# A change to a kernel

A Trainium2 kernel in raw Bass. Each change is traced through the code before it is run; then its result is given, and at the end why.

## The inputs

From the reference program:

~~~python
D_MODEL = 1024
BATCH = 1
SEQ = 512
DEPTH = 1
CHUNK = 64
Q_BLOCK = 128
CONV_DIM = D_MODEL // 2
CONV_WIDTH = 3
N_HEADS = 8
NOPE_DIM = 64
ROPE_DIM = 32
V_DIM = 64
Q_LORA = 384
KV_LORA = 256
ROPE_THETA = 10000.0
D_FF = 2816
PLE_DIM = 256
EPS = 1e-6
QK_DIM = NOPE_DIM + ROPE_DIM
SPLIT_SIZES = (CONV_DIM, CONV_DIM, CONV_DIM, Q_LORA, KV_LORA, ROPE_DIM, D_MODEL, D_MODEL)
N_IN = CONV_DIM * 3 + Q_LORA + KV_LORA + ROPE_DIM + 2 * D_MODEL
DEPTH_2 = 2
N_MIXERS = 3
EXPAND = 2
D_INNER = EXPAND * D_MODEL
GLA_HEADS = 4
GLA_DK = D_MODEL // GLA_HEADS
GLA_DV = D_INNER // GLA_HEADS
GLA_RANK = 16
GLA_GATE_NORM = 16.0
GLA_CHUNK = 64
DSA_HEADS = 16
DSA_HEAD_DIM = D_INNER // DSA_HEADS
IDX_HEADS = 8
IDX_DIM = 64
TOPK_MAX = 256
ATTN_SCALE = DSA_HEAD_DIM ** -0.5
INDEX_SCALE = (IDX_HEADS ** -0.5) * (IDX_DIM ** -0.5)
CONV_WIDTH_2 = 31
ROPE_THETA_2 = 500000.0
DSA_ROT_DIM = DSA_HEAD_DIM // 4
IDX_ROT_DIM = IDX_DIM // 4
ALPHA = (2 * DEPTH_2) ** 0.25
NORM_EPS = 1e-5
def setup_inputs(seed=0):
    out = dict(first_inputs(seed))
    for name, value in second_inputs(seed + 1).items():
        if name != "x":
            out[name + "_2"] = value
    return out
def setup_inputs(seed=0):
    import zlib
    import numpy as np
    out = dict(_drawn_inputs(seed))
    spreads = {}
    factors = {'g_q_lat': 8.0,
     'g_kv_lat': 7.359,
     'b_ffn_conv': 7.149,
     'gla_b_a_2': 7.194,
     'gla_gn_g_2': 8.0}
    for name, (base, spread) in spreads.items():
        noise = np.random.default_rng([zlib.crc32(name.encode()), seed]).standard_normal(out[name].shape)
        drawn = base * np.exp(spread * noise) if base else spread * noise
        out[name] = __import__('jax').numpy.asarray(drawn.astype(out[name].dtype))
    for name, factor in factors.items():
        out[name] = (out[name] * factor).astype(out[name].dtype)
    return out
~~~

## The kernel

This version passes the check below. Parts that the changes do not touch are left out, as marked.

~~~python
import numpy as np
from contextlib import ExitStack
import concourse.bass as bass
from concourse import mybir
F32 = mybir.dt.float32
F32R = mybir.dt.float32r
I32 = mybir.dt.int32
U32 = mybir.dt.uint32
ACT = mybir.ActivationFunctionType
ALU = mybir.AluOpType
P = 128
T = 512
QT = T // P
D = 1024
KD = D // P
CONV = 512
JC = CONV // P
NH, NOPE, ROPE, VD = 8, 64, 32, 64
# ... lines 19 to 24 left out
MLA_SCALE = (NOPE + ROPE) ** -0.5
# ... lines 26 to 39 left out
STAGES = [("lat", 6), ("attn", NH + 3 * JC + 2), ("mix", 3 * KD), ("wo", KD), ("res1", 1),
# ... lines 41 to 45 left out
U0 = {}
_n = 0
for _name, _count in STAGES:
    U0[_name] = _n
# ... lines 50 to 52 left out
RAW = 4
SLOTS = 2
ATTN_UNITS = ["c0", "h0", "c1", "V0", "V1"] + [x for p in range(NH // 2) for x in (
    f"h{2 * p + 1}", f"c{3 * p + 2}", f"c{3 * p + 3}", f"h{2 * p + 2}", f"c{3 * p + 4}")
    if int(x[1:]) < (NH if x[0] == "h" else 3 * JC)]
def attn_unit(name):
    return U0["attn"] + ATTN_UNITS.index(name)
# ... lines 60 to 85 left out
def index_groups():
    parts = ((0, 3), (3, 6), (6, KD))
    pairs = [(q, x) for q in range(1, QT) for x in range(IH)]
    return [(n // 3, *parts[n % 3], pairs[2 * n:2 * n + 2]) for n in range(len(pairs) // 2)]
# ... lines 90 to 126 left out
    def __init__(self, sem, names, n=1):
        self.sem, self.names, self.n = sem, names, n
# ... lines 129 to 132 left out
    def at(self, name, i=0):
        return i * self.per + (self.credit + self.names.index(name) + 1)
# ... lines 135 to 143 left out
def build(nc, ins, out):
    ctx = ExitStack()
    with ctx:
        def sb(name, shape, dt):
            return ctx.enter_context(nc.sbuf_tensor(name, shape, dt))
        def sem(name):
            return ctx.enter_context(nc.semaphore(name))
        raw = sb("raw", [P, RAW, 8 * P], F32)
        w_hi = sb("w_hi", [P, SLOTS, 8, P], F32R)
        w_lo = sb("w_lo", [P, SLOTS, 8, P], F32R)
        op_hi = sb("op_hi", [P, KD, T], F32R)
        op_lo = sb("op_lo", [P, KD, T], F32R)
# ... lines 156 to 167 left out
        ps = [ctx.enter_context(nc.psum_tensor(f"bank{b}", [P, T], F32)) for b in range(8)]
# ... lines 169 to 175 left out
        def pair(at, n, x=r2):
# ... lines 177 to 188 left out
        def by_head(x):
            return x.rearrange("p (a b n) -> p a b n", b=2, n=VD)
# ... lines 191 to 203 left out
        def oz_hi(n):
            return op_hi[:, n] if n < KD else x2_hi[:, n - KD]
        def oz_lo(n):
            return op_lo[:, n] if n < KD else x2_lo[:, n - KD]
# ... lines 208 to 211 left out
        ki_hi, ki_lo = op_hi[:, 4], op_lo[:, 4]
        def qi_both(x):
            return (op_lo if x % 2 else op_hi)[:, x // 2]
        half_rows = (slice(0, ID), slice(ID, 2 * ID))
# ... lines 216 to 228 left out
            return tile
        lat_normal = [ps[b][:, :] for b in (0, 1, 2, 3, 5)]
        mla_probs, dsa_probs = packed(5), packed(7)
        def mla_query_tile(hh):
            return fx[:, 8 if hh else 3, :]
        def later_angle(n):
            return ps[4 + n][:, :]
# ... lines 236 to 242 stand in the diff
        def gla_gated_out(p):
            return (go_hi, go_lo) if p < GH - 1 else (gv_hi, gv_lo)
        def gla_gates(b):
            return fx[:, 3 + b, :]
        ga_spread = fx[:, 5:12, :].rearrange("p k t -> p (k t)")
        def gla_key(b):
            return ga_spread[:, b * GLA_SET:b * GLA_SET + T]
# ... lines 250 to 262 left out
        landed = [sem(f"landed{r}") for r in range(RAW)]
        hi_ready = sem("hi_ready")
        half_hi, half_ready = sem("half_hi"), sem("half_ready")
        split_ready = sem("split_ready")
        unit_done = sem("unit_done")
        gain_in, p_in, pos_in = sem("gain_in"), sem("p_in"), sem("pos_in")
        x_in = [sem(f"x_in{n}") for n in range(KD // 2)]
        x_first = sem("x_first")
# ... lines 271 to 276 stand in the diff
        cleared = sem("cleared")
        S = {}
        def stage(name, n, act, dve, pe):
            S[name] = {"act": Steps(sem(f"act_{name}"), act, n), "dve": Steps(sem(f"dve_{name}"), dve, n),
                       "pe": Steps(sem(f"pe_{name}"), pe, n)}
        M8 = range(KD)
        stage("start", 1,
              [f"{a}{m}" for m in M8 for a in ("hi", "sq")] + ["sqrt", "sin", "abs"],
# ... lines 285 to 288 left out
        stage("lat", 1,
              [f"sq{b}" for b in LB[:4]] + ["sqrt_q", "sq4", "hi0", "hi1", "hi2", "sqrt_kv", "hi3", "hi4", "cos"],
              ["z0", "z1", "z2", "acc1", "acc2", "z3", "quarter", "sin0", "rs_q", "z4", "n0", "n1", "acc4", "n2", "lo0", "lo1", "rs_kv", "lo2"]
# ... lines 292 to 381 left out
        def ln_stage(name):
            stage(name, 1, ["ph0", "ph1", "s2n"] + [f"sq{m}" for m in range(5)] + ["sq5", "e0", "sq6", "e1", "sq7", "e2", "e3", "e4", "sqrt", "e5", "hi0", "e6", "hi1", "e7",
                                                                            "h0", "h1"]
                  + [f"{a}{m}" for m in range(2, KD) for a in ("hi", "h")],
                  ["pl0", "pl1", "y0", "y1", "s1", "y2", "s2", "c0", "c1", "y3", "s3", "v1", "c2", "y4", "s4", "v2", "c3", "y5", "s5", "v3", "c4",
# ... lines 387 to 426 left out
        ORDER = ["start", "lat", "attn", "mix", "wo", "res1", "up0", "rope", "down0", "up1", "down1", "res2",
# ... lines 428 to 444 left out
        def enter(eng, who, name, others=("act", "dve", "pe"), after=None):
# ... lines 446 to 450 left out
            eng.sem_inc(mine.sem, mine.credit)
# ... lines 452 to 457 left out
        def _(sp):
            def load(u, r):
                sp.dma_start(raw[:, r, :], ins["weights"][bass.ds(u, 1)].rearrange("a p n -> (a p) n")).then_inc(landed[r], 16)
            def load_attn(name, r):
# ... lines 462 to 464 left out
                if name[0] == "h":
                    u = U0["attn"] + int(name[1:])
                    sp.dma_start(raw[:, r, 0:3 * P], ins["weights"][u, :, 0:3 * P]).then_inc(landed[r], 16)
                    if int(name[1:]) % 2 == 0:
                        for b in range(2):
                            o = VD * (1 - b)
                            head = ins["weights"][u + b, :, 3 * P:5 * P].rearrange("p (k n) -> p k n", k=2)
                            keys = raw[:, r, 3 * P:5 * P].rearrange("p (k n) -> p k n", k=2)
                            sp.dma_start(keys[:, :, o:o + VD], head[:, :, o:o + VD]).then_inc(keys_in, 16)
                    return
                heads = ins["weights"][U0["attn"]:U0["attn"] + NH].rearrange("(a b) p n -> p b a n", b=2)
                for b in range(2):
                    o = (3 + int(name[1])) * P + b * VD
                    sp.dma_start(raw[:, r, 0:T].rearrange("p (a b n) -> p b a n", b=2, n=VD)[:, b], heads[:, b, :, o:o + VD]).then_inc(v_in[int(name[1])], 16)
            def load_dsa(u, name, r):
# ... lines 480 to 485 left out
                else:
# ... lines 487 to 489 left out
                    sp.dma_start(raw[:, r, :].rearrange("p (a n) -> p a n", a=2),
                                 ins["weights"][first:first + 2, :, o:o + 4 * P].rearrange("a p n -> p a n")).then_inc(landed[r], 16)
            def load_from(u, r):
                sp.dma_start(raw[:, r, :], ins["weights"][u]).then_inc(landed[r], 16)
            def load_rank(u, r):
                sp.dma_start(raw[0:32, r, :], ins["weights"][u, 0:32]).then_inc(landed[r], 16)
                for g in range(1, QT):
                    sp.dma_start(raw[32 * g:32 * g + 32, r, :], ins["weights"][u, 0:32]).then_inc(rank_in, 16)
            def load_index_keys(r):
                keys, weights = U0["idx"] + 2, U0["idx"] + 5
                blocks = raw[:, r, :].rearrange("p (k n) -> p k n", n=P)
                sp.dma_start(blocks[:, :, ID:ID + IH], ins["weights"][weights].rearrange("p (k n) -> p k n", n=P)[:, :, 0:IH]).then_inc(wi_in, 16)
                sp.wait_ge(wi_in, 16)
                sp.dma_start(blocks[:, :, 0:ID], ins["weights"][keys].rearrange("p (k n) -> p k n", n=P)[:, :, 0:ID]).then_inc(landed[r], 16)
# ... lines 504 to 527 left out
            for u in range(RAW, first * RAW):
                sp.wait_ge(split_ready, u - RAW + 1)
# ... lines 530 to 537 left out
            def load_rounds(first, rounds, ahead=2):
                with sp.Fori(first, rounds) as k:
                    for r in range(RAW):
                        sp.wait_ge(split_ready, k * RAW + (r - RAW + 1))
                        load(k * RAW + (r - ahead), r)
            def load_round(k):
                for u in range(k * RAW, (k + 1) * RAW):
                    sp.wait_ge(split_ready, u - RAW + 1)
# ... lines 546 to 558 left out
            for u in range(gla_first * RAW, gla_rounds * RAW):
                sp.wait_ge(split_ready, u - RAW + 1)
                load_gla(GLA_UNITS[u - U0["gla"]], u % RAW)
            load_rounds(gla_rounds, rounds)
            for u in range(rounds * RAW, n):
                sp.wait_ge(split_ready, u - RAW + 1)
# ... lines 565 to 578 left out
        def _(pool):
            values = [attn_unit("V0"), attn_unit("V1")]
            pairs = [attn_unit(f"h{n}") for n in range(0, NH, 2)]
            queries = [attn_unit(f"h{n}") for n in range(1, NH, 2)]
            def missing(u):
                return sum(x % RAW == u % RAW and u > x for x in values)
            convs = [attn_unit(f"c{n}") for n in range(3 * JC)]
            def split_half(u, r):
                s, n = r % SLOTS, sorted(convs).index(u) + 1
                pool.wait_ge(unit_done, u - (SLOTS - 1))
                hi, lo = [w[:, s].rearrange("p k n -> p (k n)")[:, 0:4 * P] for w in (w_hi, w_lo)]
                pool.sem_inc(pool_held, 1)
                pool.tensor_scalar(hi, raw[:, r, 0:4 * P], 1.0, 0.0, ALU.mult, ALU.add).then_inc(half_hi, 1)
                pool.wait_ge(half_hi, n)
                pool.tensor_tensor(lo, raw[:, r, 0:4 * P], hi.bitcast(F32), ALU.subtract).then_inc(half_ready, 1)
            def split(u, r, free, w=8 * P, at=0, done=None):
                s = r % SLOTS
                if free:
                    pool.wait_ge(unit_done, done or u - (SLOTS - 1))
                hi = w_hi[:, s].rearrange("p k n -> p (k n)")[:, at:w]
                lo = w_lo[:, s].rearrange("p k n -> p (k n)")[:, at:w]
                pool.sem_inc(pool_held, 1)
# ... lines 601 to 606 stand in the diff
                pool.sem_inc(pool_held, 1)
                pool.tensor_scalar(hi, x, 1.0, 0.0, ALU.mult, ALU.add).then_inc(hi_ready, 1)
                pool.wait_ge(hi_ready, u + 1)
                pool.tensor_tensor(lo, x, hi.bitcast(F32), ALU.subtract).then_inc(split_ready, 1)
            def split_rank_up(u, r):
                pool.wait_ge(rank_in, 16 * (QT - 1))
                pool.sem_inc(pool_held, 1)
                pool.tensor_scalar(rank_up, raw[:, r, :], 1.0, 0.0, ALU.mult, ALU.add).then_inc(hi_ready, 1)
                pool.wait_ge(hi_ready, u + 1)
                rows = slice(32, 64)
                pool.tensor_tensor(rank_up[rows], raw[rows, r, :], rank_up[rows].bitcast(F32), ALU.subtract).then_inc(split_ready, 1)
                pool.wait_ge(split_ready, u + 1)
            first, rounds = -(-U0["mix"] // RAW), LOADS // RAW
            rank_round = gla_low_unit // RAW
            for u in range(first * RAW):
                r = u % RAW
                if u in values:
                    pool.wait_ge(v_in[values.index(u)], 32)
                    split(u, r, True, T)
                else:
                    pool.wait_ge(landed[r], 16 * (u // RAW + 1 - missing(u)))
                    if u in convs:
# ... lines 629 to 634 stand in the diff
                    for r in range(RAW):
                        pool.wait_ge(landed[r], k * 16 + (16 - 16 * missing(first * RAW + r)))
                        split(k * RAW + r, r, True)
            split_rounds((first, rank_round))
            for u in range(rank_round * RAW, (rank_round + 2) * RAW):
                pool.wait_ge(landed[u % RAW], 16 * (u // RAW + 1 - missing(u)))
                if u == gla_low_unit:
# ... lines 642 to 653 left out
        def _(pe):
# ... lines 655 to 658 left out
            def blocks(o, s, kbs, xh, xl, stop=True, start=True):
                for n, (kb, k) in enumerate(kbs):
                    mm = split_mm(o, w_hi[:, s, kb], w_lo[:, s, kb], xh[:, k], xl[:, k],
                                  start and n == 0, stop and n == len(kbs) - 1)
                return mm
            def unit(u, parity, bank, xh=op_hi, xl=op_lo):
                pe.wait_ge(split_ready, u + 1)
                blocks(ps[bank][:, :], parity, [(k, k) for k in range(8)], xh, xl).then_inc(unit_done, 1)
# ... lines 667 to 683 left out
            def blockwise(u0, before, units=range(4)):
                d = S[before]["dve"]
                for c in units:
                    pe.wait_ge(split_ready, u0 + c + 1)
                    for kk in range(2):
                        k = 2 * c + kk
                        pe.wait_ge(d.sem, d.at(f"lo{k}"))
                        for m in range(4):
                            mm = split_mm(ps[m][:, :], w_hi[:, (u0 + c) % 2, 4 * kk + m], w_lo[:, (u0 + c) % 2, 4 * kk + m],
                                          op_hi[:, k], op_lo[:, k], k == 0, k == KD - 1)
                    mm.then_inc(unit_done, 1)
            a, d, z = enter(pe, "pe", "start")
            blockwise(U0["lat"], "start", range(2))
# ... lines 697 to 699 left out
            blockwise(U0["lat"], "start", range(2, 4))
            a, d, z = enter(pe, "pe", "lat", ())
            u = U0["lat"]
            pe.wait_ge(split_ready, u + 5)
            blocks(ps[5][:, :], 0, [(k, k) for k in range(6)], op_hi, op_lo, stop=False)
            pe.wait_ge(d.sem, d.at("acc2"))
            z.done(row_sum(4, 0, acc), "sum_q")
# ... lines 707 to 720 stand in the diff
                if n >= 3 * JC:
                    mix_gate(n - 3 * JC, first, end)
                    return
                u = attn_unit(f"c{n}")
                if first < 4 < end:
                    conv_unit(n, first, 4)
                    conv_unit(n, 4, end)
                    return
                if first == 4:
                    pe.wait_ge(split_ready, u + 1)
                if first == 0:
                    pe.wait_ge(half_ready, n + 1)
                    if n >= 2:
                        j, part = divmod(n - 2, 3)
                        pe.wait_ge(d.sem, d.at(f"{('ct', 'cc', 'cb')[part]}_{j}"))
                mm = blocks(ps[1 + n % 2][:, :], u % 2, [(k, k) for k in range(first, end)], op_hi, op_lo, end == 8, first == 0)
                if end == 8:
                    mm.then_inc(unit_done, 1)
            def mix_gate(n, first, end):
                u = U0["mix"] + n
                if first == 0:
                    pe.wait_ge(split_ready, u + 1)
# ... lines 743 to 746 left out
                mm = blocks(ps[n][:, :], u % 2, [(k, k) for k in range(first, end)], op_hi, op_lo, end == 8, first == 0)
                if end == 8:
                    mm.then_inc(unit_done, 1)
            def mla_query(n):
                if n >= NH:
                    return
                u = attn_unit(f"h{n}")
                pe.wait_ge(split_ready, u + 1)
# ... lines 755 to 758 left out
                mm = blocks(ps[0][:, :], u % 2, [(k, k) for k in range(3)], qn_hi, qn_lo)
# ... lines 760 to 763 left out
            def mla_keys(n):
# ... lines 765 to 767 left out
                blocks(ps[0][:, :], attn_unit(f"h{n}") % 2, [(3 + k, k) for k in range(2)], kvn_hi, kvn_lo).then_inc(unit_done, 1)
# ... lines 769 to 786 left out
                    mm = pe.transpose(ps[5 + q % 2][:, kt * P:(kt + 1) * P], p[:, kt * P:(kt + 1) * P], ident)
                z.done(mm, f"t{q}_{n}")
            def mla_values(n):
                pe.wait_ge(d.sem, d.at(f"l2_{n}"))
                if n:
                    pe.wait_ge(d.sem, d.at(f"ol_{n - 1}"))
                for kt in range(QT):
                    c = kt * P
# ... lines 795 to 802 stand in the diff
            conv_unit(1, 0, 8)
            pe.wait_ge(lat_d.sem, lat_d.at("kr"))
            for k in range(2):
                u = attn_unit(f"V{k}")
                pe.wait_ge(split_ready, u + 1)
                wh, wl = [w[:, u % 2, 0:4].rearrange("p k n -> p (k n)") for w in (w_hi, w_lo)]
                for t in range(QT):
                    mm = split_mm(ps[3 + t][:, :], kvn_hi[:, k, t * P:(t + 1) * P], kvn_lo[:, k, t * P:(t + 1) * P], wh, wl, k == 0, k == 1)
                mm.then_inc(unit_done, 1)
            for p in range(NH // 2):
# ... lines 813 to 815 left out
                conv_unit(c, 0, 1)
# ... lines 817 to 819 left out
                conv_unit(c, 1, 2)
                mla_score(1, x)
                mla_score(2, x)
                conv_unit(c, 2, 3)
                mla_score(3, x)
                conv_unit(c, 3, 8)
                conv_unit(c + 1, 0, 1)
# ... lines 827 to 830 left out
                conv_unit(c + 1, 1, 4)
                mla_turn(2, x)
                conv_unit(c + 1, 4, 5)
                mla_score(2, y)
                mla_score(3, y)
                conv_unit(c + 1, 5, 7)
                mla_turn(3, x)
                conv_unit(c + 1, 7, 8)
                mla_query(x + 2)
                mla_values(x)
                conv_unit(c + 2, 0, 2)
                mla_turn(1, y)
                conv_unit(c + 2, 2, 3)
                mla_keys(x + 2)
                mla_turn(0, y)
                conv_unit(c + 2, 3, 4)
                mla_turn(3, y)
                conv_unit(c + 2, 4, 5)
                mla_turn(2, y)
                conv_unit(c + 2, 5, 8)
# ... lines 851 to 853 left out
            def mix_out(u, s, m):
                pe.wait_ge(split_ready, u + 1)
                blocks(ps[4 * m + 2][:, :], s, [(k, k) for k in range(4)], ya_hi, ya_lo)
                blocks(ps[4 * m + 3][:, :], s, [(4 + k, k) for k in range(4)], ob_hi, ob_lo).then_inc(unit_done, 1)
# ... lines 858 to 881 left out
            pe.wait_ge(split_ready, u + 1)
            blocks(ps[0][:, :], u % 2, early, mix_hi, mix_lo, stop=False)
            pe.wait_ge(split_ready, u + 2)
            blocks(ps[1][:, :], (u + 1) % 2, early[:4], mix_hi, mix_lo, stop=False)
            pe.wait_ge(mix_d.sem, mix_d.at("lob", mix_last))
            blocks(ps[0][:, :], u % 2, late, mix_hi, mix_lo, start=False).then_inc(unit_done, 1)
            blocks(ps[1][:, :], (u + 1) % 2, early[4:] + late, mix_hi, mix_lo, start=False).then_inc(unit_done, 1)
            for m in range(2, KD):
                u = U0["wo"] + m
                pe.wait_ge(split_ready, u + 1)
# ... lines 892 to 894 left out
            def ple_part(name, m, bank, xh, xl, parts=range(2)):
                z, u = S[name]["pe"], U0[name]
                mm = blocks(ps[bank][:, :], u % 2, [(2 * (m % 4) + n, n) for n in parts], xh, xl, 1 in parts, 0 in parts)
                if 1 not in parts:
# ... lines 899 to 905 left out
            pe.wait_ge(split_ready, U0["res1"] + 1)
# ... lines 907 to 919 left out
            for c in range(4):
                s = (u + c) % 2
                pe.wait_ge(split_ready, u + c + 1)
                for kk in range(2):
                    k = 2 * c + kk
                    pe.wait_ge(a.sem, a.at(f"hi{k}"))
                    for m in range(4):
                        if k == 0 and m >= 2:
                            pe.wait_ge(a.sem, a.at(f"e{m}"))
                        pe.matmul(ps[m][:, :], w_hi[:, s, 4 * kk + m], op_hi[:, k], start=k == 0, stop=False)
                        pe.matmul(ps[m][:, :], w_lo[:, s, 4 * kk + m], op_hi[:, k], start=False, stop=False)
                    pe.wait_ge(d.sem, d.at(f"lo{k}"))
                    for m in range(4):
                        mm = pe.matmul(ps[m][:, :], w_hi[:, s, 4 * kk + m], op_lo[:, k], start=False, stop=k == KD - 1)
# ... lines 934 to 936 left out
            pe.wait_ge(split_ready, u + 1)
            pe.wait_ge(a.sem, a.at(f"sq{KD - 2}"))
            blocks(ps[4][:, :], u % 2, [(k, k) for k in range(3)], op_hi, op_lo, stop=False)
# ... lines 940 to 948 left out
            blocks(ps[4][:, :], u % 2, [(k, k) for k in range(3, 6)], op_hi, op_lo, stop=False, start=False)
            pe.wait_ge(d.sem, d.at("rs2"))
            z.done(row(ps[6], ln_column(3)), "row2")
            blocks(ps[4][:, :], u % 2, [(k, k) for k in range(6, KD)], op_hi, op_lo, start=False).then_inc(unit_done, 1)
            res1_a = a
            for half in (0, 1):
# ... lines 955 to 982 left out
                if half == 0:
                    with pe.Fori(0, 2) as i:
                        for m2 in range(2):
# ... lines 986 to 988 left out
                            for v in range(3):
                                c = 3 * m2 + v
                                pe.wait_ge(split_ready, i * 6 + (U0[name] + c + 1))
                                for kb in range(8):
# ... lines 993 to 999 left out
                                    mm = split_mm(ps[2 * m2 + m][:, :], w_hi[:, s, kb], w_lo[:, s, kb],
# ... lines 1001 to 1004 left out
                else:
                    for g in range(KD // 2):
# ... lines 1007 to 1009 left out
                        for v in range(3):
                            u = U0[name] + 3 * g + v
                            pe.wait_ge(split_ready, u + 1)
                            for kb in range(min(8, 2 * HJ - 8 * v)):
# ... lines 1014 to 1016 left out
                                mm = split_mm(ps[(2 * g + m) % 4][:, :], w_hi[:, u % 2, kb], w_lo[:, u % 2, kb],
                                              f_hi[:, k], f_lo[:, k], k == 0, k == HJ - 1)
                            mm.then_inc(unit_done, 1)
            def res_blockwise(u, a, d, embedded, columns=range(4), parts=range(2)):
                for c in columns:
                    s = (u + c) % 2
                    pe.wait_ge(split_ready, u + c + 1)
                    for kk in parts:
                        k = 2 * c + kk
                        pe.wait_ge(a.sem, a.at(f"hi{k}"))
                        for m in range(4):
                            if k == 0 and m >= 2 and embedded:
                                pe.wait_ge(a.sem, a.at(f"e{4 + m}"))
                            pe.matmul(ps[m][:, :], w_hi[:, s, 4 * kk + m], op_hi[:, k], start=k == 0, stop=False)
                            pe.matmul(ps[m][:, :], w_lo[:, s, 4 * kk + m], op_hi[:, k], start=False, stop=False)
                        pe.wait_ge(d.sem, d.at(f"lo{k}"))
                        for m in range(4):
                            mm = pe.matmul(ps[m][:, :], w_hi[:, s, 4 * kk + m], op_lo[:, k], start=False, stop=k == KD - 1)
# ... lines 1035 to 1038 left out
            pe.wait_ge(split_ready, U0["res2"] + 1)
# ... lines 1040 to 1071 left out
            pe.wait_ge(split_ready, gla_low_unit + 1)
            for k in M8:
                if k >= KD - 2:
                    pe.wait_ge(res3_d.sem, res3_d.at(f"lo{k}"))
                pe.matmul(ps[4][0:64, :], rank_down[:, k], op_hi[:, k], start=k == 0, stop=False, skip_group_check=True)
                mm = pe.matmul(ps[4][0:32, :], rank_down[:, k, 0:32], op_lo[:, k], start=False, stop=k == KD - 1, skip_group_check=True)
# ... lines 1078 to 1107 left out
            def gla_values(c, p):
                u = gla_unit(f"v{c}_{p}")
                pe.wait_ge(split_ready, u + 1)
                for t in range(QT):
# ... lines 1112 to 1120 left out
                    for kk in range(2):
                        k = 2 * c + kk
                        wh = w_hi[:, u % 2, 4 * kk:4 * kk + 4].rearrange("p k n -> p (k n)")
                        wl = w_lo[:, u % 2, 4 * kk:4 * kk + 4].rearrange("p k n -> p (k n)")
                        mm = split_mm(ps[t][:, :], op_hi[:, k, t * P:(t + 1) * P], op_lo[:, k, t * P:(t + 1) * P],
# ... lines 1126 to 1137 left out
            def gla_products(b, p):
# ... lines 1139 to 1144 left out
                for j in range(QT):
                    t, o = slice(j * P, (j + 1) * P), GLA_PACK[j]
                    later = slice(o, o + T - j * P)
# ... lines 1148 to 1150 left out
            def gla_out(p):
# ... lines 1152 to 1154 left out
                for b in GLA_BLOCKS:
                    if p == 0 and 4 + b == q0_bank(1):
                        pe.wait_ge(a.sem, a.at("q0c_1"))
                    for j in range(QT):
                        if b == GLA_BLOCKS[0]:
                            pe.wait_ge(d.sem, d.at(f"atl{j}_{p}"))
                        later = slice(GLA_PACK[j], GLA_PACK[j] + T - j * P)
# ... lines 1162 to 1168 left out
            def gla_project(p, first=0, end=KD):
# ... lines 1170 to 1173 left out
                for m in range(first, end):
# ... lines 1175 to 1177 left out
                    if m % 2 == 0:
                        pe.wait_ge(split_ready, u + 1)
# ... lines 1180 to 1193 left out
                    for k in GLA_ORDER:
                        if m == 0:
                            pe.wait_ge(d.sem, d.at(f"ol{k}_{p}"))
                        mm = blocks(ps[bank][:, :], u % 2, [(4 * (m % 2) + k, k)], oh, ol, k == GLA_ORDER[-1], k == GLA_ORDER[0])
# ... lines 1198 to 1206 left out
            def ln_rows(name):
                a, d, z = S[name]["act"], S[name]["dve"], S[name]["pe"]
                def project(m):
                    c = m // 4
                    if m % 4 == 0:
                        pe.wait_ge(split_ready, U0[name] + c + 1)
# ... lines 1213 to 1217 left out
                    mm = blocks(ps[m % 3][:, :], (U0[name] + c) % 2, [(2 * (m % 4) + n, n) for n in range(2)], p_hi, p_lo)
# ... lines 1219 to 1239 left out
            def ln_blockwise(u0, name):
                a, d = S[name]["act"], S[name]["dve"]
                for c in range(4):
                    s = (u0 + c) % 2
                    pe.wait_ge(split_ready, u0 + c + 1)
                    for kk in range(2):
                        k = 2 * c + kk
                        pe.wait_ge(a.sem, a.at(f"hi{k}"))
                        for m in (2, 3, 0, 1):
                            if k == 0 and m < 2:
                                pe.wait_ge(a.sem, a.at(f"e{6 + m}"))
                            pe.matmul(ps[m][:, :], w_hi[:, s, 4 * kk + m], op_hi[:, k], start=k == 0, stop=False)
                            pe.matmul(ps[m][:, :], w_lo[:, s, 4 * kk + m], op_hi[:, k], start=False, stop=False)
                        pe.wait_ge(d.sem, d.at(f"lo{k}"))
                        for m in (2, 3, 0, 1):
                            mm = pe.matmul(ps[m][:, :], w_hi[:, s, 4 * kk + m], op_lo[:, k], start=False, stop=k == KD - 1)
# ... lines 1256 to 1315 left out
            def index_part(n, first, end):
                if first == 0:
                    pe.wait_ge(split_ready, u + n + 1)
                for k in range(first, end):
                    pe.wait_ge(before.sem, before.at(f"lo{k}"))
                    mm = split_mm(ps[n][:, :], w_hi[:, (u + n) % 2, k], w_lo[:, (u + n) % 2, k], x2_hi[:, k], x2_lo[:, k],
# ... lines 1322 to 1332 left out
            pe.wait_ge(split_ready, u + 7)
            blocks(ps[2][:, :], (u + 6) % 2, [(k, k) for k in range(KD)], x2_hi, x2_lo).then_inc(unit_done, 1)
            def index_gate(n, first, end):
                if first == 0:
                    pe.wait_ge(split_ready, dsa_unit(f"z{n}") + 1)
                    pe.wait_ge(a.sem, a.at("vf" if n == 0 else "wi" if n == 1 else f"z{n - 2}"))
                mm = blocks(ps[7 if n % 2 else 2][:, :], dsa_unit(f"z{n}") % 2, [(k, k) for k in range(first, end)], x2_hi, x2_lo,
# ... lines 1340 to 1367 left out
            def dsa_projection(n, first, end):
                if first == 0:
                    pe.wait_ge(split_ready, dsa_unit(f"p{n}") + 1)
# ... lines 1371 to 1412 left out
            def dsa_out(pair, c, first=0, end=8):
                u = dsa_unit(f"P{pair}c{c}")
                if first == 0:
                    pe.wait_ge(split_ready, u + 1)
# ... lines 1417 to 1487 left out
        def _(act):
# ... lines 1489 to 1555 left out
            def mla_query_in(n):
                if n >= NH:
                    return
                if n % 2:
                    act.wait_ge(unit_done, attn_unit(f"h{n}") + 1)
# ... lines 1561 to 1565 left out
            def mla_key_high(n):
                if n >= NH:
                    return
                act.wait_ge(unit_done, attn_unit(f"h{n - n % 2}") + 1)
# ... lines 1570 to 1603 left out
            act.wait_ge(unit_done, attn_unit("V1") + 1)
# ... lines 1605 to 2124 left out
        def _(dve):
# ... lines 2126 to 2135 left out
            def at(tile, i):
                return tile[:, bass.ds(i, 1), :].rearrange("p a t -> p (a t)")
# ... lines 2138 to 2147 left out
            def rotate(steps, step, n, i, f, tmp, table, rows, half):
                size = 2 * half
                swap = [(r + half) % size + (r - r % size) if r % 32 < size else r for r in range(32)]
                if step == "sw":
                    dve.sem_inc(dve_held, 1)
# ... lines 2153 to 2200 left out
            lat = fx[:, 3:8, :]
            def scaled(b):
                dve.wait_ge(unit_done, U0["lat"] + max(b, 3) + 1)
# ... lines 2204 to 2276 left out
            def mla_mask(q, n):
# ... lines 2278 to 2280 left out
                dve.sem_inc(dve_held, 1)
# ... lines 2282 to 2300 left out
            def conv_scaled(step, j):
# ... lines 2302 to 2304 left out
                dve.wait_ge(unit_done, attn_unit(f"c{n}") + 1)
# ... lines 2306 to 2375 left out
            def mix_column(i, m, x, gate_a, gate_b, both):
# ... lines 2377 to 2382 left out
                dve.wait_ge(unit_done, u + both)
# ... lines 2384 to 2437 left out
            for half in (0, 1):
# ... lines 2439 to 2465 left out
                if half == 0:
# ... lines 2467 to 2478 left out
                    for step, part in enumerate(TURN):
                        for n in range(2):
                            sync(d, f"red{step}{n}" if step else f"whole{n}")
                            stt(d, f"red{step + 1}{n}", later_angle(n), later_turns(n), -part, later_angle(n), ALU.mult, ALU.add)
# ... lines 2483 to 2485 left out
                    for n in range(2):
                        sync(a, f"abs{n}")
                        d.done(dve.tensor_scalar(later_turns(n), later_turns(n), -1.0, np.pi / 2, ALU.mult, ALU.add), f"quarter{n}")
                    for n in range(2):
                        sync(a, f"sin{n}")
                        d.done(dve.tensor_scalar(rope_sin[:, 1 + n, :], rope_sin[:, 1 + n, :], const("sign")[:, 1 + n:2 + n], None, ALU.mult), f"sin{n}")
# ... lines 2492 to 2509 left out
            def res_sum(m, f, g, spread, tile, kept):
                if m >= 2:
                    sync(a, f"{kept}{m - 2}")
                stt(d, f"sc{m}", tile(m), f[:, m], gcol(g, m), spread, ALU.mult, ALU.mult)
                sync(d, f"sc{m}")
                add(d, f"h{m}", tile(m), tile(m), h[:, m])
            def res_low(m, tile):
                sync(a, f"hi{m}")
                lo(d, f"lo{m}", op_lo[:, m], tile(m), op_hi[:, m])
# ... lines 2519 to 2559 left out
            d.done(dve.tensor_tensor_scan(later_keys, ones, ident, 1.0, ALU.mult, ALU.subtract), "later")
# ... lines 2561 to 2567 left out
            for c, n in enumerate(QK):
                d.done(dve.tensor_scalar(h[:, c], ps[c][:, :], GDK ** -0.5 if c < 2 else 1.0, None, ALU.mult), n)
# ... lines 2570 to 2572 left out
            def gla_log_gate(m):
                sync(gate_a, f"ln{m}")
                sync(gate_d, f"mn{m}")
                d.done(dve.tensor_tensor(ebuf[:, m], gate_low(m), ebuf[:, m], ALU.subtract), f"g{m}_0")
            def gla_scans(b, p):
# ... lines 2578 to 2583 left out
                d.done(dve.tensor_tensor_scan(gl, const("ones"), g, 0.0, ALU.mult, ALU.add), f"sgl{b}_{p}")
                sync(d, f"sgl{b}_{p}")
                middles = gl.rearrange("p (j t) -> p j t", t=P)[:, :, CHUNK - 1]
                d.done(dve.tensor_scalar(st[:, 8 * b:8 * b + 4], middles, -1.0 / GATE_NORM, None, ALU.mult), f"ne{b}_{p}")
                d.done(dve.tensor_scalar(st[:, 8 * b + 4:8 * b + 8], middles, 1.0 / GATE_NORM, None, ALU.mult), f"po{b}_{p}")
# ... lines 2589 to 2600 left out
            def gla_queries(b, p, blocks):
# ... lines 2602 to 2605 left out
                for j in blocks:
# ... lines 2607 to 2617 left out
            def gla_weights(p):
                sync(z, f"A1_{p}")
                dve.sem_inc(dve_held, 1)
                for j in GLA_PIECES:
                    d.done(dve.copy_predicated(gla_product(j)[:, 0:P], later_keys.bitcast(U32), const("causal")[:, 0:P]), f"cp{j}_{p}")
                for j in GLA_PIECES:
                    later = slice(GLA_PACK[j], GLA_PACK[j] + T - j * P)
# ... lines 2625 to 2632 left out
            def gla_gated(b, p):
                sync(a, f"z{b}_{p}")
                sync(a, f"osq{b}_{p}")
                stt(d, f"on{b}_{p}", gla_tile(b), h[:, 4 + b], gcol("gla_gn_g_2", p * 4 + b), ps[4 + b][:, :], ALU.mult, ALU.mult)
# ... lines 2637 to 2740 left out
            def layer_norm(name, k, ready, bank):
# ... lines 2742 to 2756 left out
                def centre(m):
# ... lines 2758 to 2761 left out
                    stt(d, f"c{m}", ln_centred(m), mean, -1.0 / (2 * P), fbuf[:, m], ALU.mult, ALU.add)
# ... lines 2763 to 2785 left out
                d.done(dve.tensor_scalar(mu, ln_sums[:, 0:QT], 1.0 / D, None, ALU.mult), "mu")
                sync(d, "mu")
                sync(a, "s2n")
                d.done(dve.tensor_tensor(off, mu, half, ALU.subtract), "dl")
# ... lines 2790 to 2793 left out
                stt(d, "var", var, squares[:, 0:QT], 1.0 / D, off, ALU.mult, ALU.subtract)
                def shifted(m):
                    if m == 0:
                        sync(z, "mean")
                    d.done(dve.tensor_tensor(fbuf[:, m], fbuf[:, m], ln_mean, ALU.subtract), f"a{m}")
                def scaled(m):
# ... lines 2800 to 2802 left out
                    stt(d, f"b{m}", ln_scaled(m), fbuf[:, m], gcol("ln_g_2", k * KD + m), ln_rs, ALU.mult, ALU.mult)
                def low(m):
                    sync(a, f"hi{m}")
                    stt(d, f"lo{m}", op_lo[:, m], ln_scaled(m), gcol("ln_b_2", k * KD + m), op_hi[:, m].bitcast(F32), ALU.add, ALU.subtract)
# ... lines 2807 to 2845 left out
            def index_rotate(b, rows, table, half):
# ... lines 2847 to 2853 left out
                dve.sem_inc(dve_held, 1)
# ... lines 2855 to 2858 left out
                d.done(dve.tensor_tensor(x, x, turned, ALU.subtract), f"qa{b}")
            for b in range(5):
                index_rotate(b, slice(0, ID) if b == 4 else slice(0, P), 2, ID // 8)
# ... lines 2862 to 2866 left out
            index_rotate(5, slice(0, 32), 1, DHD // 8)
            sync(a, "kh")
            lo(d, "kl", dk_lo[:, 0], ps[INDEX_BANKS[5]][:, :], dk_hi[:, 0])
            def index_scored(n, q, x):
# ... lines 2871 to 2873 left out
                if x == 0:
                    d.done(dve.tensor_scalar(s, rel, wt, None, ALU.mult), f"sc{q}{x}")
                else:
                    sync(d, f"sc{q}{x - 1}")
                    stt(d, f"sc{q}{x}", s, rel, wt, s, ALU.mult, ALU.add)
# ... lines 2879 to 2910 left out
            for q in range(1, QT):
                s = fx[:, 3 + q, 0:P * (q + 1)]
                sync(d, f"mr{q}_{TOPK // 8 - 1}")
                d.done(dve.tensor_scalar(s, s, 0.5 * TAKEN, MASKED, ALU.is_gt, ALU.mult), f"sel{q}")
            a, d, z = enter(dve, "dve", "dsa", ())
            def dsa_rope(step, n):
# ... lines 2917 to 2922 left out
                rotate(d, step, f"_{n}", 0, dsa_query_tile(n % 2), fx[:, 11, :], 1, slice(0, 32), DHD // 8)
# ... lines 2924 to 2926 left out
            def dsa_mask(q, n):
                sync(z, f"s{q}_{n}")
                bias = fx[:, 3 + q, 0:P * (q + 1)] if q else const("causal")[:, T - P:T]
                dve.sem_inc(dve_held, 1)
# ... lines 2931 to 2935 left out
            def dsa_turned_low(q, n):
                sync(a, f"h{q}_{n}")
                t = slice(q * P, (q + 1) * P)
# ... lines 2939 to 2989 left out
def weight_units(a):
    units = []
    def put(*parts):
        u = np.zeros((P, 8 * P), np.float32)
        at = 0
        for x in parts:
            x = x.reshape(P, -1)
            u[:, at:at + x.shape[1]] = x
            at += x.shape[1]
        units.append(u)
    def col(w, c, n=P):
        return blocks_of(w, slice(None), slice(c, c + n))
    def wide(w, pieces):
        x = np.zeros((w.shape[0], P), np.float32)
        for at, c, n in pieces:
            x[:, at:at + n] = w[:, c:c + n]
        return col(x, 0)
# ... lines 3007 to 3019 left out
    c_r = c_kv + KVL
    c_ga = c_r + ROPE
    blockwise([col(w, c_q + b * P) for b in range(4)])
    for b in range(4, (QL + KVL) // P):
        put(col(w, c_q + b * P))
    put(wide(w, [(0, c_r, ROPE), (64, c_r, ROPE)]))
    wq, wkv = a["w_q_up"][0], a["w_kv_up"][0]
# ... lines 3027 to 3035 stand in the diff
    for m in range(KD):
        put(col(w, c_ga + m * P))
        put(col(w, c_ga + D + m * P))
        put(col(a["w_a_out"][0], m * P), col(a["w_b_out"][0], m * P))
    for m in range(KD):
        put(col(a["w_o"][0], m * P))
    projection(a["w_ple_proj"][0])
    w = a["w_ffn_up"][0]
    for half in range(2):
# ... lines 3045 to 3052 left out
        for m in range(0, KD, 2):
            both = np.concatenate([col(down, m * P), col(down, (m + 1) * P)], axis=1)
            for v in range(3):
                put(both[:, 8 * v:8 * v + 8])
# ... lines 3057 to 3062 left out
    put(wide(w, [(0, 2 * qk + 2 * DI, GRANK)]))
# ... lines 3064 to 3087 left out
    put(wide(w, [(0, c_ki, ID), (ID, c_ki, ID)]))
    put(col(w, c_k))
    put(col(w, c_v))
    put(wide(w, [(0, c_wi, IH)]))
# ... lines 3092 to 3103 left out
def constants():
    c = np.zeros((P, CONSTS), np.float32)
    def put(name, x):
        c[:, C0[name]:C0[name] + x.shape[1]] = x
# ... lines 3108 to 3125 left out
    tables = [frequencies(THETA_1, ROPE, 32), frequencies(THETA_2, DHD // 4, 32), frequencies(THETA_2, ID // 4, ID)]
# ... lines 3127 to 3151 left out
~~~

## The check

Each version is built for the chip and then run in the instruction-level simulator with its race detector on. The run must end, and the outputs must be finite and agree with the reference within bounds. A version can fail by a data race, a semaphore race, a deadlock, NaN or inf, wrong values, a read of memory that it has not written, or a refusal by the build. The simulator fills memory that was never written with NaN and refuses most reads of bytes that still belong to an earlier tile.

## Change 1, to the kernel above

~~~diff
--- before.py
+++ after.py
@@ -236,7 +236,7 @@
         def later_turns(n):
             return fx[:, 9 + n, :]
         krows = (slice(64, 128), slice(0, 64))
-        rrows = (slice(0, 32), slice(64, 96))
+        rrows = (slice(0, 64), slice(64, 128))
         orows = (slice(0, 64), slice(64, 128))
         rs_square, conv_a, conv_c, conv_y, conv_b = fx[:, 2, :], fx[:, 1, :], fx[:, 9, :], fx[:, 10, :], fx[:, 11, :]
         GLA_ORDER = (0, 3, 1, 2)
@@ -271,6 +271,7 @@
         cst_in, out_sem = sem("cst_in"), sem("out_sem")
         v_in = [sem(f"v_in{k}") for k in range(2)]
         wi_in = sem("wi_in")
+        turned_hi = sem("turned_hi")
         keys_in = sem("keys_in")
         rank_in = sem("rank_in")
         pool_held, dve_held = sem("pool_held"), sem("dve_held")
@@ -601,6 +602,17 @@
                 pool.tensor_scalar(hi, raw[:, r, at:w], 1.0, 0.0, ALU.mult, ALU.add).then_inc(hi_ready, 1)
                 pool.wait_ge(hi_ready, u + 1)
                 pool.tensor_tensor(lo, raw[:, r, at:w], hi.bitcast(F32), ALU.subtract).then_inc(split_ready, 1)
+            def split_turned_keys(u, r):
+                s = r % SLOTS
+                pool.wait_ge(unit_done, u - (SLOTS - 1))
+                def of(x, b):
+                    return x.rearrange("p (k a b n) -> p k a b n", a=2, b=2, n=ROPE)[:, :, :, b]
+                hi, both = [w[:, s].rearrange("p k n -> p (k n)") for w in (w_hi, w_lo)]
+                pool.sem_inc(pool_held, 1)
+                pool.tensor_scalar(hi, raw[:, r, :], 1.0, 0.0, ALU.mult, ALU.add).then_inc(hi_ready, 1)
+                pool.tensor_scalar(of(both, 0), of(raw[:, r, :], 0), 1.0, 0.0, ALU.mult, ALU.add).then_inc(turned_hi, 1)
+                pool.wait_ge(hi_ready, u + 1)
+                pool.tensor_tensor(of(both, 1), of(raw[:, r, :], 0), of(hi.bitcast(F32), 0), ALU.subtract).then_inc(split_ready, 1)
             def split_rank_down(u, r):
                 x = raw[:, r, :].rearrange("p (k n) -> p k n", n=P)[:, :, 0:32]
                 hi, lo = rank_down[:, :, 0:32], rank_down[:, :, 32:64]
@@ -629,6 +641,9 @@
                         split_half(u, r)
                     if u in pairs:
                         pool.wait_ge(keys_in, 32 * (pairs.index(u) + 1))
+                    if u == U0["lat"] + 5:
+                        split_turned_keys(u, r)
+                        continue
                     split(u, r, u >= SLOTS, 5 * P if u in pairs else 3 * P if u in queries else 8 * P, 4 * P if u in convs else 0)
             def split_rounds(some):
                 with pool.Fori(*some) as k:
@@ -707,14 +722,23 @@
             blocks(ps[5][:, :], 0, [(k, k) for k in range(6, KD)], op_hi, op_lo, start=False).then_inc(unit_done, 1)
             pe.wait_ge(d.sem, d.at("rs_q"))
             z.done(row(ps[7], ln_column(3)), "root_q")
+            def turned_keys(parts):
+                for k in parts:
+                    pe.matmul(ps[6][:, :], w_lo[:, 1, k], op_hi[:, k], start=k == 0, stop=False)
+                    mm = pe.matmul(ps[6][:, :], w_hi[:, 1, k], op_lo[:, k], start=False, stop=k == KD - 1)
+                return mm
             pe.wait_ge(split_ready, u + 6)
-            blocks(ps[6][:, :], 1, [(k, k) for k in range(4)], op_hi, op_lo, stop=False)
+            pe.wait_ge(turned_hi, 1)
+            turned_keys(range(6))
             pe.wait_ge(d.sem, d.at("acc4"))
             z.done(row_sum(4, 0, fx[:, 9, :]), "sum_kv")
-            blocks(ps[6][:, :], 1, [(k, k) for k in range(4, 6)], op_hi, op_lo, start=False, stop=False)
+            turned_keys(range(6, KD)).then_inc(unit_done, 1)
+            c0 = attn_unit("c0")
+            pe.wait_ge(half_ready, 1)
+            pe.wait_ge(d.sem, d.at("lo1"))
+            blocks(ps[1][:, :], c0 % 2, [(k, k) for k in range(2)], op_hi, op_lo, stop=False)
             pe.wait_ge(d.sem, d.at("rs_kv"))
             z.done(row(ps[4], ln_column(4)), "root_kv")
-            blocks(ps[6][:, :], 1, [(k, k) for k in range(6, KD)], op_hi, op_lo, start=False).then_inc(unit_done, 1)
             lat_d = d
             a, d, z = enter(pe, "pe", "attn", ())
             def conv_unit(n, first, end):
@@ -795,8 +819,8 @@
                     pe.matmul(ps[7][:, c:T], av[:, kt, n], apt_hi[:, kt, c:T], start=kt == 0, stop=False)
                     mm = pe.matmul(ps[7][:, c:T], av[:, kt, n], apt_lo[:, kt, c:T], start=False, stop=kt == QT - 1)
                 z.done(mm, f"o_{n}")
+            conv_unit(0, 2, 8)
             pe.wait_ge(lat_d.sem, lat_d.at("lo2"))
-            conv_unit(0, 0, 8)
             mla_query(0)
             pe.wait_ge(lat_d.sem, lat_d.at("lo4"))
             mla_keys(0)
@@ -3027,9 +3051,9 @@
     for n in range(NH):
         q, k = n * (NOPE + ROPE), n * (NOPE + VD)
         if n % 2 == 0:
-            put(wide(wq, [(0, q + NOPE, ROPE), (64, q, NOPE)]), wide(wkv, [(0, k + NOPE, VD), (64, k, NOPE)]))
+            put(wide(wq, [(0, q + NOPE, ROPE), (32, q + NOPE, ROPE), (64, q, NOPE)]), wide(wkv, [(0, k + NOPE, VD), (64, k, NOPE)]))
         else:
-            put(wide(wq, [(0, q, NOPE), (64, q + NOPE, ROPE)]), wide(wkv, [(0, k, NOPE), (64, k + NOPE, VD)]))
+            put(wide(wq, [(0, q, NOPE), (64, q + NOPE, ROPE), (96, q + NOPE, ROPE)]), wide(wkv, [(0, k, NOPE), (64, k + NOPE, VD)]))
     for j in range(JC):
         for part in (1, 2, 0):
             put(col(w, part * CONV + j * P))
~~~

### Trace

1. Hunks, in the diff's order.
 - `rrows` widens from 32 to 64 rows per head parity.
 - New semaphore `turned_hi`.
 - New Pool function `split_turned_keys`, using `raw[:, r]`, `w_hi[:, s]`, `w_lo[:, s]`, `hi_ready`, `turned_hi`, `split_ready`.
 - The Pool loop calls it for unit `U0["lat"] + 5`, then `continue`.
 - PE: bank 6 is filled by `turned_keys`; unit 5's `unit_done` moves ahead of `root_kv`; blocks 0 and 1 of c0 go to bank 1 during the lat stage.
 - PE: `conv_unit(0, 2, 8)` replaces `conv_unit(0, 0, 8)`, ahead of the `lo2` wait.
 - Host: rope columns of `wq` are put twice in each head's block.

2. Numbers. `STAGES` begins with `("lat", 6)`, so `U0["lat"]` = 0 and `U0["attn"]` = 6. `ATTN_UNITS` starts c0, h0, c1, V0, V1, hence c0 = 6, h0 = 7, c1 = 8, V0 = 9. Unit 5 has r = 5 % 4 = 1 and s = 1. The literal slot 1 in `w_lo[:, 1, k]` agrees, and `c0 % 2` = 0 agrees with r = 2, s = 0.

3. Arithmetic of the keys. Each 128-column block of unit 5 is `wide(w, [(0, c_r, ROPE), (64, c_r, ROPE)])`: rope in columns 0–31 and 64–95, zeros elsewhere. `(k a b n)` with a = 2, b = 2, n = 32 gives 8·2·2·32 = 1024, the row length. `of(x, 0)` is columns 0–31 and 64–95; `of(x, 1)` is 32–63 and 96–127. So `both` holds Wh in b = 0 and Wl = W − Wh in b = 1, while `hi` holds Wh and zeros.
 `w_lo` times `op_hi` puts Wh·xh in rows 0–31 and Wl·xh in rows 32–63. `w_hi` times `op_lo` adds Wh·xl to rows 0–31 and zero to rows 32–63. The two row groups sum to the usual three-product split. All bytes of slot 1 of `w_lo` are covered: b = 0 by the copy, b = 1 by the subtraction.

4. Does the score recover that sum? Even heads place query rope at 0 and again at 32, with nope at 64; odd heads use 64 and 96, with nope at 0. `krows` remains 64–128 and 0–64, disjoint from the new `rrows`. Rotation is linear, so q·R(k0) + q·R(k1) is q·R(k0 + k1).
 In `rotate` the swap list covers 32 rows with `size` 32 for a half of 16, so it turns within each 32-row group. The table must hold the same angle in rows 32–63 as in 0–31; `frequencies(THETA_1, ROPE, 32)` takes 32 where the index table takes ID for two 64-row heads, so it reads as a period that fills every group. The body, the sign column of table 0, and the uses of `rrows` are left out. No printed line contradicts the widening, but it is not proved.

5. Pool operands. Each view has partition plus (k, a, n): three free dims, innermost step 1, all SBUF. The Trainium skill bars GpSimd from PSUM. The FP32R destinations are the same kinds of output as in `split`. Shapes match: [128, 8, 2, 32] on both sides of the copy and in all three operands of the subtraction. Legal.

6. Pool counts. Before the call, `landed[1]` is awaited at 16·(5 // 4 + 1) = 32, as `missing(5)` is 0 (values start at 9). `pool.wait_ge(unit_done, 4)` means units 0–3 are finished, and unit 3 was slot 1's previous user. The first instruction raises `hi_ready` to 6, and the subtraction waits for 6 before reading `hi`. `split_ready` becomes 6. The skipped `split` would have raised the same two counters once each, so later waits of u + 1 keep their values.

7. Does anyone use the middle copy before it ends? Its write goes to b = 0 of `w_lo`, the subtraction's to b = 1: disjoint bytes. PE waits for both `split_ready` 6 and `turned_hi` 1, so both halves of `w_lo` and, through the `hi_ready` wait inside Pool, `w_hi` are in place.
 The copy also reads `raw[:, 1]`. SP refills that slot for u = 9 after `sp.wait_ge(split_ready, 6)`, without a wait on `turned_hi`. Can V0's DMA overtake the copy's read? `split_ready` 6 comes from the following Pool instruction. The Trainium skill's GPSIMD page says a core starts instruction N+1 as soon as it finishes its share of N, and that completion needs all eight cores; so completion of the subtraction implies every core has finished its share of the copy. Each core reads its own 16 partitions, so its warning about another core's partitions does not bite here. The order holds on the chip; a detector that ignored queue order would object, which makes this the thinnest ordering.

8. Slot reuse. Unit 7 (h0) overwrites slot 1 after `unit_done` 6, raised by the final matmul of `turned_keys(range(6, KD))`. The skill says matmuls complete in program order, so all sixteen have ended. Unit 6 takes slot 0 once `unit_done` is 5, raised by unit 4.

9. Bank 6 group. `start` holds only on the `w_lo` product at k = 0, `stop` only on the `w_hi` product at k = 7. The `row_sum` between goes to bank 4. The removed calls covered k = 0–3, 4–5, 6–7; the new ones 0–5, 6–7. Complete.

10. Bank 1 taken early. `lat_normal` uses banks 0, 1, 2, 3, 5, so bank 1 holds latent block 1 until normalised and split. Is it free after `lo1`? The last reader of block 1's normal is the low part, which needs the high part, and `hi1` is on ACT ahead of it; the DVE order is n0, n1, acc4, n2, lo0, lo1, rs_kv, lo2. After `d.at("lo1")` both readers have gone. `d` is still the lat stage's DVE, as the next `enter` comes later. The body writing `lo1` is left out, but the same release is implied for bank 2 by `lo2` before `conv_unit(1, 0, 8)`.

11. Can the new waits lock? `lo1` needs `hi1`, then `n1`, then `rs_q` and `root_q`, all supplied by PE instructions already issued. `acc4`, which precedes `lo1` on DVE, was already awaited for `sum_kv`. `rs_kv` follows `lo1` on DVE and needs `sqrt_kv`, after `hi2`, and `sum_kv`, issued earlier. `half_ready` 1 needs unit 6 split in half: its load waits for `split_ready` 3, and Pool reaches it after unit 5 with `unit_done` 5. No cycle.

12. Rest of c0. `conv_unit(0, 2, 8)` recurses into (2, 4) and (4, 8). The former has no wait, but `half_ready` 1 was taken and the first half covers blocks 0–3. The latter waits for `split_ready` 7. `start` is `first == 0`, false in both, so bank 1 accumulates onto blocks 0 and 1; the intervening `root_kv` is in bank 4. `unit_done` becomes 7, after unit 5's 6. Moving it ahead of `lo2` touches bank 1 only; bank 0 in `mla_query(0)` and bank 2 still follow `lo2`.

13. Rows 32–63 of the key tiles formerly had to be zero for a 128-row contraction, as even heads use rows 0–31 and 64–127. The unit's zero weight columns (step 3) left them zero in bank 6; how bank 6 reaches the key tiles lies in left-out lines, and `cleared` exists but its use is not printed.

14. Weighing. The printed counters, slots, banks and algebra close. The riskiest new access is the early write of bank 1, closed by `pe.wait_ge(d.sem, d.at("lo1"))`. Remaining doubt: unseen uses of `rrows` and table rows (wrong values), and the raw-slot read in step 7 (race). A pass is the likelier forecast.

Verdict before the run: it passes the check (chance of passing: 73 in 100).

### Result

The version passed the check.

## Why change 1 passed

A near version failed with a data race:

~~~text
PsumBankConflict: PSUM bank conflict (core 0): PE WRITE(bank1) and the earlier Activation READ(bank1) both use PSUM bank 1, partitions 0-31, and nothing orders them: the earlier instruction is Activation instruction #29 and engine PE is only synchronized with Activation instructions through #27.
Prior Instruction I-9335 : ACT Activation wait:S[dve_lat]>=40 out=[dt.float32r@area_49_set+512:[[8192, 128], [1, 512]]] in=[dt.float32@bank1_set:[[512, 128], [1, 512]], 0, 1, 0] func=ActivationFunctionType.Copy  update:S[act_lat]++1
[cut]
~~~

From that version to this one:

~~~diff
--- before.py
+++ after.py
@@ -736,4 +736,5 @@
             c0 = attn_unit("c0")
             pe.wait_ge(half_ready, 1)
+            pe.wait_ge(d.sem, d.at("lo1"))
             blocks(ps[1][:, :], c0 % 2, [(k, k) for k in range(2)], op_hi, op_lo, stop=False)
             pe.wait_ge(d.sem, d.at("rs_kv"))
@@ -819,6 +820,6 @@
                     mm = pe.matmul(ps[7][:, c:T], av[:, kt, n], apt_lo[:, kt, c:T], start=False, stop=kt == QT - 1)
                 z.done(mm, f"o_{n}")
+            conv_unit(0, 2, 8)
             pe.wait_ge(lat_d.sem, lat_d.at("lo2"))
-            conv_unit(0, 2, 8)
             mla_query(0)
             pe.wait_ge(lat_d.sem, lat_d.at("lo4"))
~~~

The easiest break is the early use of bank 1. `lat_normal` lists banks 0, 1, 2, 3 and 5, so bank 1 still holds the second latent block while that block is split. PE now starts c0 there with `blocks(ps[1][:, :], c0 % 2, [(k, k) for k in range(2)], op_hi, op_lo, stop=False)`, inside the lat stage.

The preceding `pe.wait_ge(d.sem, d.at("lo1"))` keeps it right. `lo1` is the low part and needs the high part, so both the ACT copy and the DVE read of the bank are over by then. The body of `lo1` is left out, so this chain is read from the names.

The near version lacks that wait. Its message names PE WRITE(bank1) against Activation READ(bank1), a Copy into float32r, Activation #29, with PE synchronized only through #27. That copy is likely `hi1`. `half_ready` comes from Pool's weight split and orders nothing about that read. In the kernel before the change, `lat_d.at("lo2")` stood before `conv_unit(0, 0, 8)` and protected the bank.

The deciding rule, from the message and the Trainium skill's PSUM page, is that two engines must not use one bank and quadrant unordered; the page says the chip raises an error and does not arbitrate. The chip was not run.

The trace in hindsight. The forecast was right. Step 10 decided it: it found bank 1 still held by the latent block and closed it on `lo1`, the wait whose absence made the near version fail.

One step says too much. Step 13 holds that rows 32–63 of the key tiles formerly had to be zero, but the removed `put(wide(wq, [(0, q + NOPE, ROPE), (64, q, NOPE)])` leaves the query's own columns 32–63 zero, so as far as the printed lines go finite key rows there would have added nothing. The counts recompute: `landed[1]` at 32, `split_ready` 6 before unit 9's load, `unit_done` 4 before unit 5's split.

Steps 4, 10 and 13 rested on left-out lines, the table rows in step 4 being a guess. In the simulator the pass settles the doubts on `rrows`, the table rows, the former zero rows, and the raw-slot read of step 7; none of these is settled for a chip.

To carry over. When a matmul group is moved earlier into a PSUM bank that still holds an operand of the previous stage, check that PE waits for the last reader of that bank on every engine, since a wait for the weights gives no such order.
